# A change to a kernel

A Trainium2 kernel in raw Bass. Each change is traced through the code before it is run; then its result is given, and at the end why.

## The inputs

From the reference program:

~~~python
D_MODEL = 1024
BATCH = 1
SEQ = 1024
DEPTH = 1
DEC_BATCH = 8
DEC_SEQ = 1
PAST_LEN = 1024
PAGE_SIZE = 128
MIX_WIDTH = D_MODEL
HEAD_DIM = 64
CONV_A_WIDTH = MIX_WIDTH // 4
CONV_A_KERNEL = 31
H_DELTA = (3 * MIX_WIDTH) // (8 * HEAD_DIM)
H_FOX = (3 * MIX_WIDTH) // (8 * HEAD_DIM)
DELTA_WIDTH = H_DELTA * HEAD_DIM
FOX_WIDTH = H_FOX * HEAD_DIM
SHORT_CONV = 4
DELTA_CHUNK = 64
Q_BLOCK = 128
FORGET_BIAS_INIT = 2.0
D_FF = ((-(-8 * D_MODEL // 3) + 255) // 256) * 256
SPLITS = [
    CONV_A_WIDTH,
    2 * CONV_A_WIDTH,
    2 * CONV_A_WIDTH + 3 * DELTA_WIDTH,
    2 * CONV_A_WIDTH + 4 * DELTA_WIDTH,
    2 * CONV_A_WIDTH + 4 * DELTA_WIDTH + H_DELTA,
    2 * CONV_A_WIDTH + 4 * DELTA_WIDTH + 2 * H_DELTA,
    2 * CONV_A_WIDTH + 4 * DELTA_WIDTH + 2 * H_DELTA + 3 * FOX_WIDTH,
]
N_IN = SPLITS[-1] + H_FOX
kernel_name = 'hymba_conformer_gdn_fox_step'
~~~

The reference program's inputs, by name, type and shape:

~~~text
x_prompt: float32 [1, 1024, 1024]
x_sample: float32 [8, 1, 1024]
cache_k: float32 [1, 80, 128, 6, 64]
cache_v: float32 [1, 80, 128, 6, 64]
cache_logf: float32 [1, 80, 128, 6]
page_table: int32 [8, 8]
state_conv_a: float32 [1, 8, 30, 256]
state_conv_b: float32 [1, 8, 3, 1152]
state_delta: float32 [1, 8, 6, 64, 64]
w_in: float32 [1, 1024, 3218]
conv_a_w: float32 [1, 31, 256]
conv_a_b: float32 [1, 256]
ln_a_g: float32 [1, 256]
ln_a_b: float32 [1, 256]
conv_b_w: float32 [1, 4, 1152]
a_log: float32 [1, 6]
dt_bias: float32 [1, 6]
norm_b_g: float32 [1, 64]
f_bias: float32 [1, 6]
w_out: float32 [1, 1024, 1024]
g_pre_mix: float32 [1, 1024]
g_post_mix: float32 [1, 1024]
g_pre_ffn: float32 [1, 1024]
g_post_ffn: float32 [1, 1024]
w_gate: float32 [1, 1024, 2816]
w_up: float32 [1, 1024, 2816]
w_down: float32 [1, 2816, 1024]
~~~

## The kernel

This version passes the check below. Parts that the changes do not touch are left out, as marked.

~~~python
from contextlib import ExitStack
import concourse.bass as bass
import numpy as np
from concourse import mybir
F32 = mybir.dt.float32
F32R = mybir.dt.float32r
I32 = mybir.dt.int32
ALU = mybir.AluOpType
ACT = mybir.ActivationFunctionType
AX_X = mybir.AxisListType.X
P = 128
D = 1024
SEQ = 1024
NS = 8
T = SEQ + NS
KD = D // P
NG = 3
# ... lines 18 to 22 left out
PAIRS = H // 2
# ... lines 24 to 29 left out
NC = SEQ // P
# ... lines 31 to 40 left out
NPROJ = FIRST_TILES + QC_TILES
T_A, T_GATE, T_QB, T_KB, T_VB, T_Z, T_QC, T_KC = 0, 2, 4, 7, 10, 13, 16, 19
NEG = -1e30
SCALE = HD ** -0.5
RMS_EPS = 1e-6
LN_EPS = 1e-5
G_PRE_MIX, G_POST_MIX, G_PRE_FFN, G_POST_FFN, CONV_A_B, LN_G, LN_B, CONV_A_W = 0, 8, 16, 24, 32, 34, 36, 38
# ... lines 48 to 53 left out
O_PROJ = O_VTOK + 9 * NV * 4 + 24
O_H = O_PROJ + NPROJ * T * 4
O_W = O_H + 2 * KD * T * 4
O_END = 229344
COLS = KD * T * 4
# ... lines 59 to 72 left out
def semaphores(nc, ctx, *names):
    got = [nc.alloc_semaphore(n) for n in names]
    ctx.own.extend(got)
    return got
def constants(nc, m):
    off = O_CONST
    def put(name, shape, dt=F32):
        nonlocal off
        t = nc.alloc_sbuf_tensor_at(name, shape, dt, offset=off)
        n = 4
        for s in shape[1:]:
            n *= s
        off += (n + 31) // 32 * 32
        return t
# ... lines 87 to 96 left out
    m.causal = put("causal", [P, P])
# ... lines 98 to 115 left out
    at = nc.alloc_sbuf_tensor_at
    m.fs_logf = at("fs_logf", [P, NS, NPAGE, H], F32, offset=O_FOX)
    m.fs_s = at("fs_s", [P, NS, NPAGE, H], F32, offset=O_FOX + NS * NPAGE * H * 4)
# ... lines 119 to 122 left out
    off = past + 288
# ... lines 124 to 133 left out
    at = nc.alloc_sbuf_tensor_at
# ... lines 135 to 147 left out
    at = nc.alloc_sbuf_tensor_at
# ... lines 149 to 174 left out
def load_bias(eng, m, h, to, signal):
    line = m.c_dram[h * NC:(h + 1) * NC].rearrange("t p -> (t p)").unsqueeze(0)
    eng.dma_start(to[:], line.to_broadcast([P, SEQ])).then_inc(signal, 16)
class RowNorm:
    def __init__(self, nc, ctx, tag, off):
        at = nc.alloc_sbuf_tensor_at
        self.sums, self.mean, self.root, self.work = [
            at(f"{tag}_{t}", [P, NC + 1], F32, offset=off + n * 64) for n, t in enumerate(("sums", "mean", "root", "work"))]
        self.squared, self.with_eps, self.rooted, self.inverted, self.chain = semaphores(
            nc, ctx, *[f"{tag}_{n}" for n in ("squared", "with_eps", "rooted", "inverted", "chain")])
        self.steps = 0
    def square(self, act, src, junk, c, n):
        act.activation(junk, src, ACT.Square, accum_out=self.sums[0:n, c:c + 1]).then_inc(self.squared, 1)
# ... lines 188 to 232 left out
        at = nc.alloc_sbuf_tensor_at
        self.raw = [at(f"{tag}_raw{s}", [P, KD, P], F32, offset=off + s * 4096) for s in range(2)]
        self.lo = [at(f"{tag}_wlo{s}", [P, KD, P], F32R, offset=off + s * 4096) for s in range(2)]
        self.hi = [at(f"{tag}_whi{s}", [P, KD, P], F32R, offset=off + 8192 + s * 4096) for s in range(2)]
        self.end = off + 16384
def load_norm_rows(nc, m, h_hi, h_lo):
    with Phase(nc) as ctx:
        at = nc.alloc_sbuf_tensor_at
# ... lines 241 to 243 left out
        off = O_PROJ
# ... lines 245 to 258 left out
        ps = ctx.enter_context(nc.psum_tensor("ps_rows", [P, 4, 512], F32))
        (ident_in, g_in, const_in, params_in, gate_cols_in, w_hi_cut, w_lo_cut, scaled, turned, hi_done, lo_done, multiplied, copied,
         cleared, cols_turned, cols_done, warm, next_cut) = semaphores(
# ... lines 262 to 264 left out
        x_in = semaphores(nc, ctx, *[f"x_in{n}" for n in range(4)])
        w_in = semaphores(nc, ctx, *[f"wv_in{k}" for k in range(KD)])
        w = m.w_in[0].rearrange("(k p) n -> p k n", p=P)
        with nc.Block() as block:
# ... lines 269 to 363 left out
            def _(dve):
                def scale(c):
# ... lines 366 to 442 left out
def project_and_convolve(nc, m, h_hi, h_lo, begun):
    with Phase(nc) as ctx:
        at = nc.alloc_sbuf_tensor_at
# ... lines 446 to 493 left out
        in_a.at = of_tile(T_A) + 4608
# ... lines 495 to 522 left out
        (w_hi, w_lo, multiplied, act_out, conv_links, b_conv, b_raw, silu_done, squared, u_done, zeroed, a_conv,
         a_samples, b_samples, states_in, sum_rooted, a_squared, a_rooted,
         a_inverted, a_centred, a_scaled, filled, emptied_dve, emptied_act, chain, stored, a_stored, b_stored) = semaphores(
# ... lines 526 to 530 left out
        picks_set, sel_in, sel_cut, ones_cut, inv_cut = semaphores(
            nc, ctx, *["pc_" + n for n in ("picks_set", "sel_in", "sel_cut", "ones_cut", "inv_cut")])
        k_stored = semaphores(nc, ctx, *[f"pc_k_stored{b0}" for b0 in range(2)])
        args, exps, ones, logs, gates_done, later_summed, own_done, k_own_stored, gates_stored, head_cut = semaphores(
            nc, ctx, *["gt_" + n for n in ("args", "exps", "ones", "logs", "done", "later_summed", "own_done", "k_own_stored", "stored", "head_cut")])
        cum_exps, beta_exp_done = semaphores(nc, ctx, "gt_cum_exps", "gt_beta_exp")
        (first_kept, first_argued, first_decayed, first_scaled, first_q_exp, first_qd, first_lower, first_qk, first_chosen,
         first_t_done) = semaphores(nc, ctx, *["d0_" + n for n in (
# ... lines 539 to 544 left out
        flat = lambda t: t.rearrange("p b g h -> p (b g h)")
# ... lines 546 to 583 left out
        with nc.Block() as block:
# ... lines 585 to 798 left out
            def _(act):
# ... lines 800 to 814 left out
                def silu(j):
                    act.wait_ge(b_conv, j + 1)
                    act.activation(m.proj[:, T_QB + j], m.proj[:, T_QB + j], ACT.Silu).then_inc(silu_done, 1)
                    if j < 6:
# ... lines 819 to 823 left out
                        act.activation(sq[j % 2][:], m.proj[:, T_QB + j], ACT.Square).then_inc(squared, 1)
# ... lines 825 to 847 left out
                act.activation(rate[:], m.rows6[:, H:2 * H], ACT.Exp).then_inc(exps, 1)
                act.activation(b[:], raw_gates[:, :, H:2 * H], ACT.Exp, scale=-1.0).then_inc(exps, 1)
                act.wait_ge(args, 1)
                act.activation(e[:], ww[:], ACT.Exp, scale=-1.0).then_inc(exps, 1)
# ... lines 852 to 857 left out
                for s in range(1, N):
# ... lines 859 to 880 left out
                    if s == 8:
                        act.copy(flat(m.fs_logf[:]), empty("page_bias")[:, 0:NS * NPAGE * H]).then_inc(emptied_act, 1)
# ... lines 883 to 894 left out
                    if s == 16:
                        act.activation(m.exps[:].rearrange("p k c n -> p (k c n)"), empty("cums")[:, 0:3 * NC * H],
                                       ACT.Exp).then_inc(cum_exps, 1)
                        act.mul(neg_c[:], empty("c_sum")[:, 0:NC * H].rearrange("p (t h) -> p h t", h=H), -1.0 / SCALE).then_inc(
                            emptied_act, 1)
                    if s == 17:
                        act.mul(m.fs_q_rows[:], empty("own_q")[0:NS, 0:DW], SCALE).then_inc(emptied_act, 1)
# ... lines 902 to 911 left out
                    if s == 19:
                        act.activation(root_a[:], empty("a_sums")[0:NG * 32, 0:TG], ACT.Sqrt, scale=1.0 / CA,
                                       bias=m.eps[0:NG * 32, 1:2]).then_inc(a_rooted, 1)
                        out_rows(2, 0)
                        act.wait_ge(first_argued, 1)
                        act.activation(m.d_decay0[:], m.d_decay0[:], ACT.Exp).then_inc(first_decayed, 1)
                        act.activation(m.d_qd0[:], m.first_rows[:, 0], ACT.Exp).then_inc(first_q_exp, 1)
# ... lines 919 to 925 left out
                    if s == 21:
                        act.copy(m.fs_own_all[:], empty("own")[:, 0:NS * H]).then_inc(emptied_act, 1)
                        act.wait_ge(a_scaled, 2 * NG)
                        for j in range(2):
                            act.activation(m.yT[:, j], gate[:, j], ACT.Silu, scale=m.cols_a[:, LN_G + j:LN_G + j + 1],
                                           bias=m.cols_a[:, LN_B + j:LN_B + j + 1])
# ... lines 932 to 934 left out
            def _(dve):
# ... lines 936 to 938 left out
                done = [0]
# ... lines 940 to 962 left out
                def conv(s):
# ... lines 964 to 971 left out
                    dve.tensor_copy(raw_b[:, j], ps[:, 2, SEQ - KB + 1 - 2 * TG:TG]).then_inc(b_raw, 1)
# ... lines 973 to 1021 left out
                dve.sem_inc(args, 1)
                dve.wait_ge(exps, 3)
                step(dve.tensor_scalar(ww[:], e[:], 1.0, None, ALU.add))
                dve.sem_inc(ones, 1)
# ... lines 1026 to 1036 left out
                dve.sem_inc(gates_done, 1)
# ... lines 1038 to 1044 left out
                for s in range(1, N):
# ... lines 1046 to 1061 left out
                    if s == 18:
                        for g in range(NG):
# ... lines 1064 to 1070 left out
                            dve.sem_inc(emptied_dve, 1)
                    if s == 20:
                        for g in range(NG):
# ... lines 1074 to 1078 left out
                            dve.sem_inc(emptied_dve, 1)
# ... lines 1080 to 1117 left out
                    elif s in (16, 17):
                        tap_some(4)
                        assert s == 16 or done[0] == 2 * KA, done
# ... lines 1121 to 1127 left out
                    if s == 7:
                        dve.memset(later[:, :, NPAGE - 1], 0.0).then_inc(later_summed, 1)
                        dve.wait_ge(m.logf_in, 16 * NS * NPAGE)
                        for g in reversed(range(NPAGE - 1)):
                            dve.wait_ge(later_summed, NPAGE - 1 - g)
                            dve.tensor_tensor(later[:, :, g], later[:, :, g + 1], m.fs_logf[:, :, g + 1], ALU.add).then_inc(
# ... lines 1134 to 1153 left out
                    if s == 21:
                        dve.wait_ge(first_scaled, 1)
                        dve.wait_ge(multiplied, s)
                        for n in range(2):
# ... lines 1158 to 1164 left out
                            dve.sem_inc(emptied_dve, 1)
# ... lines 1166 to 1168 left out
def delta_rule(nc, m):
    with Phase(nc) as ctx:
        at = nc.alloc_sbuf_tensor_at
        W = 2 * PAIRS * HD
        spaces = [[O_H + KD * T * 4, O_W], [m.d_far, O_TAIL_KV], [m.d_near, O_PROJ + T_QB * T * 4]]
        def put(name, shape, dt=F32):
            n = 4
            for d in shape[1:]:
                n *= d
            n = (n + 31) // 32 * 32
            space = next(s for s in spaces if s[0] + n <= s[1])
            t = at("dl_" + name, shape, dt, offset=space[0])
            space[0] += n
            return t
        tile = [P, 2 * PAIRS, HD]
        lt = [m.d_lt0] + [put(f"lt{n}", tile) for n in range(1, 3)]
# ... lines 1185 to 1191 stand in the diff
        kd = [put(f"kd{n}", tile) for n in range(2)]
        ke = put("ke", tile)
        vb = put("vb", tile)
        u = put("u", tile)
        neg_w = put("neg_w", tile)
# ... lines 1197 to 1202 stand in the diff
        stage = (4, 5)
        update, out = 6, 7
        half = lambda e: slice(e * HD, (e + 1) * HD)
        LEVELS = 5
        PIECES = ((0, 3), (3, 6), (6, 8))
        pair_up = [(n, e) for n in range(2 * PAIRS) for e in range(2)]
        names = ("state_zero", "negated", "qd_ready", "diff_added", "gram_done", "rows_done", "uw_done", "ws_done", "s_done",
                 "o_done", "q_spread", "q_exp_done", "decay_done", "u_copied", "w_copied", "o_copied", "q_copied",
                 "beta_decayed", "lt_done", "qk_done", "ke_done", "kd_done", "vb_done", "v_new_done", "s_added", "keys_used",
                 "first_masked", "tt_init", "q_zeroed", "q_high", "q_low")
        (state_zero, negated, qd_ready, diff_added, gram_done, rows_done, uw_done, ws_done, s_done,
# ... lines 1214 to 1219 stand in the diff
        keys_in = semaphores(nc, ctx, *[f"dl_keys_in{p}" for p in range(3)])
        scored = semaphores(nc, ctx, *[f"dl_scored{p}" for p in range(3)])
        tokens = lambda c, n: slice(c * P + n // PAIRS * HD, c * P + n // PAIRS * HD + HD)
        of_level = lambda c, lv: c // 2 * LEVELS + lv
        of_turn = lambda c, lv: c // 2 * LEVELS + lv + 1
# ... lines 1225 to 1227 left out
        with nc.Block() as block:
            @block.sync
            def _(sp):
                def load(b, p):
                    pages = [sp.value_load(m.pages[0:1, b * NPAGE + g:b * NPAGE + g + 1], min_val=0, max_val=NPHYS - 1)
                             for g in range(*PIECES[p])]
                    if b > 0:
                        sp.wait_ge(scored[p], b)
# ... lines 1236 to 1238 left out
                for b in range(NS):
                    for p in range(3):
                        load(b, p)
                        if p == 1 and b + 2 < NC:
# ... lines 1243 to 1249 stand in the diff
            @block.scalar
            def _(act):
                def copy_x(c, lv):
                    s = c % 2
                    act.wait_ge(x_done[s], of_level(c, lv))
# ... lines 1255 to 1260 left out
                def query_decay(c):
# ... lines 1262 to 1264 left out
                    act.activation(qd[c % 4][:], rows[c % 2][:, 0], ACT.Exp).then_inc(q_exp_done, 1)
                def exponents(c):
                    act.wait_ge(diff_added, c + 1)
                    for n in range(2 * PAIRS):
                        last = act.activation(decay[:, n], decay[:, n], ACT.Exp, bias=neg_cums[:, c, n:n + 1])
                    last.then_inc(decay_done, 1)
# ... lines 1271 to 1288 left out
                act.sem_inc(decay_done, 1)
                act.sem_inc(q_exp_done, 1)
                act.mul(neg_cums[:], m.cums[:], -1.0).then_inc(negated, 1)
# ... lines 1292 to 1294 left out
                for new, lo, hi, done in rounds():
# ... lines 1296 to 1299 left out
                    if new is not None:
                        exponents(new)
                    if lo is not None:
                        copy_query(lo)
                        copy_x(lo, 2)
                    if hi is not None:
# ... lines 1306 to 1311 stand in the diff
                        copy_w(hi)
                    if new is not None:
                        query_decay(new)
                    if hi is not None:
                        copy_u(hi)
            @block.gpsimd
            def _(pool):
# ... lines 1319 to 1345 left out
                def decay_queries(c):
                    pool.wait_ge(q_exp_done, c + 1)
                    q = m.proj[:, T_QB:T_QB + PAIRS, c * P:(c + 1) * P].rearrange("p i (b t) -> p b i t", b=2)
# ... lines 1349 to 1351 left out
                pool.sem_inc(diff_added, 1)
                pool.sem_inc(beta_decayed, 1)
                pool.sem_inc(first_masked, 1)
                pool.sem_inc(tt_init, 1)
                pool.sem_inc(qd_ready, 1)
                pool.memset(m.state[:], 0.0).then_inc(state_zero, 1)
                keep(1)
                for new, lo, hi, done in rounds():
# ... lines 1360 to 1369 left out
                    if new is not None and new + 1 < NC:
                        keep(new + 1)
                    if lo is not None:
# ... lines 1373 to 1378 stand in the diff
                chosen = lambda lv: m.levels[:, lv].bitcast(I32).unsqueeze(1).broadcast_to(tile)
                flat = lambda c, k: tt[c % 3][:, k].rearrange("p n t -> p (n t)")
                dve.sem_inc(qk_done, 1)
                dve.sem_inc(lt_done, 1)
                dve.sem_inc(t_turned[0], 1)
# ... lines 1384 to 1386 left out
                def turn_first(c):
                    dve.wait_ge(tt_init, c + 1)
                    dve.transpose(flat(c, 0), flat(c, 1)).then_inc(t_turned[c % 2], 1)
                def take_level(c, lv):
                    s = c % 2
                    dve.wait_ge(tt_done[s], of_level(c, lv))
                    dve.wait_ge(t_turned[s], of_turn(c, lv - 1))
                    if lv == LEVELS:
                        dve.copy_predicated(tt[c % 3][:, 1], chosen(lv), heads(2 * s + 1)).then_inc(t_added[s], 1)
                        return
                    dve.copy_predicated(tt[c % 3][:, 0], chosen(lv), heads(2 * s)).then_inc(t_added[s], 1)
                def turn_t(c, lv):
                    dve.wait_ge(t_added[c % 2], of_level(c, lv))
                    dve.transpose(flat(c, 1), flat(c, 0)).then_inc(t_turned[c % 2], 1)
                def score(b, p):
# ... lines 1402 to 1404 left out
                    dve.tensor_reduce(m.fs_s[:, b, g0:g1].rearrange("p g h -> p (g h)"),
                                      keys.rearrange("p g (h d) -> p (g h) d", h=H), AX_X, ALU.add).then_inc(scored[p], 1)
# ... lines 1407 to 1414 left out
                def new_state(c, b):
                    n = 2 * c + b
                    dve.wait_ge(s_done, n + 1)
# ... lines 1418 to 1427 left out
                def new_lower(c):
                    dve.wait_ge(gram_done, c + 1)
                    dve.wait_ge(beta_decayed, c + 1)
                    if c >= 3:
                        dve.wait_ge(x_done[(c - 3) % 2], of_level(c - 3, LEVELS))
# ... lines 1433 to 1452 left out
                def decay_keys(c):
                    dve.wait_ge(rows_done, c + 1)
                    if c >= 2:
                        dve.wait_ge(s_done, 2 * (c - 2) + 2)
                    dve.tensor_tensor(kd[c % 2][:], heads(stage[0]), over_t(m.exps[:, 1, c]), ALU.mult).then_inc(
                        kd_done, 1)
                for new, lo, hi, done in rounds():
                    if done is not None:
                        new_values(done, 0)
# ... lines 1462 to 1465 left out
                    if done is not None:
                        new_state(done, 0)
# ... lines 1468 to 1474 left out
                    if done is not None:
                        new_values(done, 1)
# ... lines 1477 to 1489 left out
                        turn_first(new)
                    if lo is not None:
                        score(lo, 0)
# ... lines 1493 to 1498 stand in the diff
            @block.tensor
            def _(pe):
                def lower_times_t(c, lv):
# ... lines 1502 to 1504 left out
                    else:
                        pe.wait_ge(t_added[s], of_level(c, lv - 1))
# ... lines 1507 to 1510 left out
                def next_t(c, lv):
                    s = c % 2
                    pe.wait_ge(x_copied[s], of_level(c, lv))
                    pe.wait_ge(t_turned[s], of_turn(c, lv - 1))
                    if lv == LEVELS:
                        pe.wait_ge(q_copied, c + 1)
                    for n, e in pair_up:
                        if lv < LEVELS:
# ... lines 1519 to 1529 left out
                def gram(c):
# ... lines 1531 to 1536 left out
                    for n, e in pair_up:
                        i = n % PAIRS
                        into = ps[half(e), stage[n // PAIRS], i * P:(i + 1) * P].rearrange("p (k t) -> p k t", k=2)
                        last = pe.matmul(into, m.proj[half(e), T_KB + i, tokens(c, n)],
                                         m.proj[half(e), T_QB + i:T_KB + i + 1:T_KB - T_QB, tokens(c, n)], start=True,
                                         stop=True)
                    last.then_inc(gram_done, 1)
                def turn_rows(c):
# ... lines 1545 to 1549 left out
                    for bank, t in zip(stage, (T_KB, T_VB)):
                        for n, e in pair_up:
                            last = pe.matmul(heads(bank)[half(e), n], m.proj[half(e), t + n % PAIRS, tokens(c, n)],
                                             m.ident[half(e), half(e)], start=True, stop=True)
                    last.then_inc(rows_done, 1)
                def values_and_keys(c):
                    pe.wait_ge(t_added[c % 2], of_level(c, LEVELS))
# ... lines 1557 to 1586 left out
                def from_values(c, b):
                    pe.wait_ge(v_new_done, 2 * c + b + 1)
                    for i in range(PAIRS):
# ... lines 1590 to 1592 left out
                        if i == PAIRS - 1:
                            last.then_inc(s_done, 1)
# ... lines 1595 to 1599 left out
                pe.sem_inc(gram_done, 1)
                for new, lo, hi, done in rounds():
# ... lines 1602 to 1609 left out
                    if done is not None:
                        from_state(done, 0)
# ... lines 1612 to 1615 left out
                    if done is not None:
                        from_values(done, 0)
# ... lines 1618 to 1623 left out
                    if done is not None:
                        from_state(done, 1)
# ... lines 1626 to 1630 left out
                    if lo is not None:
                        lower_times_t(lo, 3)
                    if done is not None:
# ... lines 1634 to 1639 stand in the diff
    with Phase(nc) as ctx:
        at = nc.alloc_sbuf_tensor_at
        off = O_H + KD * T * 4
# ... lines 1643 to 1648 left out
        def put(name, shape, dt=F32):
            nonlocal off
            t = at("at_" + name, shape, dt, offset=off)
            n = 4
            for d in shape[1:]:
                n *= d
            off += (n + 31) // 32 * 32
            return t
        second_bias = [put(f"bias1_{e}", [P, SEQ]) for e in range(2)]
# ... lines 1658 to 1665 stand in the diff
        third_bias = [put(f"bias2_{e}", [P, SEQ]) for e in range(2)]
        bias = (m.first_bias, second_bias, third_bias)
        off = shared
# ... lines 1669 to 1676 left out
        off = O_TAIL_KV + 2 * SEQ * 4
# ... lines 1678 to 1682 left out
        off = O_FOX - 2560
# ... lines 1684 to 1695 left out
        sq = at("at_sq", [P, PAIRS, SEQ], F32, offset=O_PROJ + 2 * KV_BYTES)
        pt = [at(f"at_pt{s}", [P, 2 * NC, P], F32, offset=O_PROJ + 3 * KV_BYTES + s * 2 * NC * P * 4) for s in range(2)]
        assert 3 * KV_BYTES + 4 * NC * P * 4 <= T_Z * T * 4
        ps = m.ps
# ... lines 1700 to 1702 left out
        half = lambda e: slice(e * HD, (e + 1) * HD)
        flat = lambda t: t.rearrange("p b g h -> p (b g h)")
        last_chunk = slice(T - P, T)
        wide = lambda g: slice(g * 512, (g + 1) * 512)
        (s_done, masked, maxed, exp_done, filled, emptied_dve, emptied_act, pv_done, y_done, p_padded, sample_mixed,
         qkv_copied, inv_done) = semaphores(
             nc, ctx, *["at_" + n for n in (
                 "s_done", "masked", "maxed", "exp_done", "filled", "emptied_dve", "emptied_act", "pv_done", "y_done",
                 "p_padded", "sample_mixed", "qkv_copied", "inv_done")])
        (states_in, ab_ready, keys_ready, logf_added, peaked, diag_done, shifted, p_done, den_summed, dx_used, decayed,
         stored, squared, small_ready, rooted, inverted, hl_zeroed, hi_done, chain, topped, den_chain, gated) = semaphores(
             nc, ctx, *["as_" + n for n in (
                 "states_in", "ab_ready", "keys_ready", "logf_added", "peaked", "diag_done", "shifted", "p_done",
                 "den_summed", "dx_used", "decayed", "stored", "squared", "small_ready", "rooted", "inverted", "hl_zeroed",
                 "hi_done", "chain", "topped", "den_chain", "gated")])
        values_in = semaphores(nc, ctx, *[f"as_values_in{s}" for s in range(2)])
        out_in = semaphores(nc, ctx, *[f"at_out_in{k}" for k in out_late])
        out_landed = {**{k: m.o_in[k] for k in m.o_early}, **dict(zip(out_late, out_in))}
        out_done, first_y_hi = semaphores(nc, ctx, "at_out_done", "at_first_y_hi")
        bias_in = [m.first_bias_in] + semaphores(nc, ctx, "at_bias_in1", "at_bias_in2")
        opening = [("v",), ("ab",)]
        plan = {u: [] for u in range(U)}
# ... lines 1725 to 1785 left out
        with nc.Block() as block:
            @block.sync
            def _(sp):
# ... lines 1789 to 1821 left out
                sp.wait_ge(s_done, 4 * NC)
# ... lines 1823 to 1827 left out
            def _(pool):
                def masks(u):
                    j, i = units[u]
                    if i == NC - 1:
                        pool.wait_ge(bias_in[j], 32)
                    for e in range(2):
                        if i < NC - 1:
                            pool.wait_ge(maxed, 2 * (u - 1) + e + 1)
                        diag = bias[j][e][:, i * P:(i + 1) * P]
                        pool.tensor_tensor(diag, diag, m.causal[:], ALU.add).then_inc(masked, 1)
                def beside(what):
# ... lines 1839 to 1846 left out
                    elif what[0] == "norm":
                        i, g = what[1:]
                        wait_emptied(pool, what)
                        part = m.yT[:, 2 + i, wide(g)]
                        pool.tensor_tensor(part, part, m.proj[:, T_Z + i, wide(g)], ALU.mult).then_inc(gated, 1)
                    elif what[0] == "norm_last":
# ... lines 1853 to 1860 stand in the diff
                    pool.tensor_tensor(keys[:, c], k_cols, ab_all[:, :, c], ALU.mult).then_inc(keys_ready, 1)
                masks(1)
                pool.memset(m.fs_p_wide[:, NS * NPAGE * H:], 0.0).then_inc(p_padded, 1)
                pool.wait_ge(logf_added, 1)
                for s in range(2):
                    pool.memset(hl[s][:].bitcast(F32), 0.0).then_inc(hl_zeroed, 1)
                for u in range(U):
                    if u + 2 < U:
                        masks(u + 2)
# ... lines 1870 to 1872 left out
            def _(pe):
                def scores(u):
                    j, i = units[u]
                    if u >= 1:
                        pe.wait_ge(maxed, 2 * u)
                    n = (i + 1) * P
                    for b in range(0, n, 512):
                        w = min(512, n - b)
                        for e in range(2):
                            mm = pe.matmul(scores_of(e)[:, b:b + w], m.proj[half(e), T_QC + j, i * P:(i + 1) * P],
                                           m.proj[half(e), T_KC + j, b:b + w], start=True, stop=True)
                            if b + w == n:
                                mm.then_inc(s_done, 1)
                def fill(n):
# ... lines 1887 to 1890 left out
                    if kind == "turn":
                        u, b0, b1 = what[1:]
                        blocks = units[u][1] + 1
                        pe.wait_ge(exp_done, 2 * u + (b1 - 1) // blocks + 1)
# ... lines 1895 to 1956 left out
                    elif kind == "tot":
                        j, g = what[1:]
                        pe.wait_ge(inv_done, 2 * j + 2 - g)
                        for k in range(HALF):
                            u = units.index((j, HALF * g + k))
                            last = pe.transpose(bank[0:2, k * P:(k + 1) * P], total[:, u], m.ident[:])
# ... lines 1963 to 2004 left out
                def sample_out(blocks):
                    for k in blocks:
# ... lines 2007 to 2010 left out
                        pe.wait_ge(out_landed[k], 16)
                        for g in range(4):
                            last = pe.matmul(ps[g * 32:g * 32 + NS, 3, 0:QUARTER], m.yT[:, k, SEQ:T],
# ... lines 2014 to 2020 stand in the diff
                    if u + 1 < U:
                        scores(u + 1)
                    for n in of_step[u]:
# ... lines 2024 to 2026 left out
                    if U - 4 <= u < U - 1:
                        sample_out(((1, 0), (2, 4), (3,))[u - U + 4])
                values(U - 1)
# ... lines 2030 to 2041 left out
            def _(act):
                def exponents(u, e):
                    w = (units[u][1] + 1) * P
                    act.wait_ge(maxed, 2 * u + e + 1)
                    act.activation(x[u % 2][e][:, 0:w], x[u % 2][e][:, 0:w], ACT.Exp, bias=neg_max[:, u, e:e + 1], scale=-1.0,
                                   accum_out=total[:, u, e:e + 1]).then_inc(exp_done, 1)
                def empty(n):
# ... lines 2049 to 2060 left out
                    elif kind == "o":
                        cols = slice(SEQ + NS // 2 * what[1], SEQ + NS // 2 * (what[1] + 1))
# ... lines 2063 to 2084 left out
                def beside(what):
                    if what[0] == "top":
                        act.wait_ge(shifted, 2)
                        act.activation(flat(m.fs_p[:]), flat(m.fs_s[:]), ACT.Exp).then_inc(p_done, 1)
                        act.activation(m.fs_own_all[:], m.fs_own_all[:], ACT.Exp).then_inc(p_done, 1)
                    elif what[0] == "square":
                        act.wait_ge(qkv_copied, 1)
                        act.activation(sq[:, what[1]], m.yT[:, 2 + what[1], 0:SEQ], ACT.Square).then_inc(squared, 1)
# ... lines 2093 to 2095 left out
                        act.activation(sq_last[:], m.yT[:, 2:2 + PAIRS, last_chunk], ACT.Square).then_inc(squared, 1)
                    elif what[0] == "root":
                        act.wait_ge(small_ready, PAIRS + 1)
                        act.activation(small[:, 1], small[:, 0], ACT.Sqrt).then_inc(rooted, 1)
# ... lines 2100 to 2109 stand in the diff
                    for k in range(3):
                        for n in ahead[k]:
                            if items[n][0] in HL:
# ... lines 2113 to 2115 left out
                        if k < 2 and u + 1 < U:
                            exponents(u + 1, k)
                    for what in plan[u]:
                        beside(what)
                    if u == U - 4:
# ... lines 2121 to 2123 left out
                    if u == U - 3:
# ... lines 2125 to 2128 left out
            def _(dve):
                step = Chain(dve, chain)
                den_step = Chain(dve, den_chain)
                def shift(u, e):
                    j, i = units[u]
                    dve.wait_ge(s_done, 2 * u + e + 1)
                    dve.wait_ge(masked, 2 * u + e + 1)
                    if u >= 2:
                        wait_filled(dve, items[turns[u - 2][-1]])
                    w = (i + 1) * P
                    dve.tensor_tensor_reduce(x[u % 2][e][:, 0:w], scores_of(e)[:, 0:w], bias[j][e][:, 0:w], -SCALE, 3e38,
                                             ALU.add, ALU.min, neg_max[:, u, e:e + 1]).then_inc(maxed, 1)
# ... lines 2141 to 2144 left out
                def mix_samples():
# ... lines 2146 to 2149 left out
                    for e in range(2):
# ... lines 2151 to 2154 left out
                        mixed(dve.tensor_tensor(m.yT[half(e), 5:8, SEQ:T], taken[half(e), :, :, e], of_heads(m.fs_den),
                                                ALU.mult))
                def empty(n):
# ... lines 2158 to 2167 left out
                    elif kind == "top":
                        dve.tensor_tensor(m.fs_s[:], m.fs_s[:], bank[:, 0:N].rearrange("p (b h) -> p b h", b=NS).unsqueeze(
# ... lines 2170 to 2172 left out
                        dve.sem_inc(emptied_dve, 1)
# ... lines 2174 to 2188 left out
                    elif kind == "sums":
# ... lines 2190 to 2197 left out
                        dve.sem_inc(emptied_dve, 1)
# ... lines 2199 to 2217 left out
                    else:
                        part = m.yT[:, 2:2 + PAIRS, SEQ:T]
# ... lines 2220 to 2222 left out
                def beside(what):
# ... lines 2224 to 2228 left out
                    elif kind == "recip":
                        j, g = what[1:]
                        u = NC * j + HALF * (1 - g)
                        dve.wait_ge(exp_done, 2 * (u + HALF))
                        dve.reciprocal(total[:, u:u + HALF], total[:, u:u + HALF]).then_inc(inv_done, 1)
                    elif kind == "inverse":
# ... lines 2235 to 2242 stand in the diff
                dve.tensor_tensor(peak[:], peak[:], m.fs_own_all[:], ALU.max).then_inc(peaked, 1)
                for u in range(U):
                    mine = [n for n in of_step[u] if not by_act[n]]
                    ahead = [], mine[:1], mine[1:]
                    for k in range(3):
                        for n in ahead[k]:
                            empty(n)
                        if k < 2 and u + 1 < U:
                            shift(u + 1, k)
# ... lines 2252 to 2255 left out
                    if u == U - 3:
# ... lines 2257 to 2261 left out
                    if u == U - 2:
# ... lines 2263 to 2265 left out
                finish(U - 1)
                for n in last_items:
                    empty(n)
def mix_and_feed(nc, m):
    with Phase(nc) as ctx:
        at = nc.alloc_sbuf_tensor_at
# ... lines 2272 to 2284 left out
        near, next_to, mid, far = O_PROJ, O_PROJ + COLS, O_PROJ + 2 * COLS, O_H + COLS
# ... lines 2286 to 2293 left out
        h2 = at("h2", [P, KD, T], F32, offset=O_H)
        h2_lo = at("h2_lo", [P, KD, T], F32R, offset=O_H)
# ... lines 2296 to 2310 left out
        off = near + 8 * STAT + 8192
# ... lines 2312 to 2326 left out
        assert far + 6 * BLOCK + 8256 <= O_END and mid + 16384 + 8256 <= O_H and 512 + 8192 <= 9472
# ... lines 2328 to 2358 left out
        ps = m.ps
# ... lines 2360 to 2410 left out
        (mix_g_in, ff_g_in, y_hi_cut, y_lo_cut, mixed, scaled, x1_done, h_done, turned, h2_done,
         own_hi_cut, own_lo_cut, t13_done, tail_done, t2_done, t4_done, moving_hi, moving_lo, b22_lo_cut) = semaphores(
# ... lines 2413 to 2416 left out
        x_in = semaphores(nc, ctx, *[f"mo_x_in{s}" for s in range(2)])
        x1_stored = semaphores(nc, ctx, *[f"mo_x1_stored{s}" for s in range(2)])
        s_taken, s_x_in, s_scaled, s_x1_done, s_x1_stored, s_h_done, s_turned, s_h2_done = semaphores(
            nc, ctx, *["mo_s_" + n for n in ("taken", "x_in", "scaled", "x1_done", "x1_stored", "h_done", "turned", "h2_done")])
        early_summed = nc.alloc_semaphore("ff_early_summed")
        (sum_ready, w_hi_cut, w_lo_cut, multiplied, s1_done, u2_done, u3_done, c11_gated, c11_hidden, c22_done, c21_done,
         c12_done, gated, hidden, step_hi, step_lo, down_done, added, end_turned, end_scaled, sums_set, summed_pool,
         summed_dve, stored, t_summed, t_stored, s3_done, s2_done, s1_sum_done, s4_done, last_hi_cut, last_lo_cut, copied,
         u3_summed, c22_summed) = semaphores(
# ... lines 2426 to 2431 left out
        w_in = semaphores(nc, ctx, "ff_w_in0", "ff_w_in1")
        hid_stored = semaphores(nc, ctx, "ff_hid_stored0", "ff_hid_stored1")
        step_in = semaphores(nc, ctx, *[f"ff_step_in{s}" for s in range(4)])
        block_in = semaphores(nc, ctx, *[f"ff_block_in{s}" for s in range(8)])
        pass_in = semaphores(nc, ctx, *[f"ff_pass_in{s}" for s in range(8)])
        x1_in = semaphores(nc, ctx, *[f"ff_x1_in{c}" for c in range(tiles)])
# ... lines 2438 to 2456 left out
        with nc.Block() as block:
            @block.sync
            def _(sp):
# ... lines 2460 to 2505 left out
                for p in range(1, tiles):
# ... lines 2507 to 2512 left out
                    if p == 2:
                        sp.wait_ge(s_x1_done, 1)
                        sp.dma_start(m.x1_dram[SEQ:T], sample_x[:]).then_inc(s_x1_stored, 16)
# ... lines 2516 to 2563 left out
            def _(pool):
# ... lines 2565 to 2611 left out
                for u in range(NF):
# ... lines 2613 to 2615 left out
                    if u % 2 == 1:
                        i = u // 2
                        for n, (done, f, a) in enumerate(((c22_done, 1, 1), (c21_done, 1, 0), (c12_done, 0, 1))):
                            pool.wait_ge(done, u + 1)
# ... lines 2620 to 2630 left out
            def _(act):
# ... lines 2632 to 2664 left out
                def gate_rest(u, n):
                    done, f, a = ((c22_done, 1, 1), (c21_done, 1, 0), (c12_done, 0, 1))[n]
                    act.wait_ge(done, u + 1)
# ... lines 2668 to 2801 left out
                act.activation(end.root[:, c0:c0 + count], end.sums[:, c0:c0 + count], ACT.Sqrt, bias=end_eps[:],
                               scale=1.0 / D).then_inc(end.rooted, 1)
            @block.vector
            def _(dve):
# ... lines 2806 to 2931 left out
                def scale(t):
# ... lines 2933 to 3275 left out
def program(nc, m):
    at = nc.alloc_sbuf_tensor_at
# ... lines 3278 to 3281 left out
    m.rows_dram = nc.dram_tensor("delta_rows", [2, 2, NC, 2 * PAIRS * HD], F32).ap()
    m.rows_stored = nc.alloc_semaphore("delta_rows_stored")
    m.rows_in = [nc.alloc_semaphore(f"delta_rows_in{s}") for s in range(2)]
# ... lines 3285 to 3290 stand in the diff
    fox_sample_tensors(nc, m)
    output_weights(nc, m)
    h_hi = at("h_hi", [P, KD, T], F32R, offset=O_H)
    h_lo = at("h_lo", [P, KD, T], F32R, offset=O_H + COLS)
    begun = load_norm_rows(nc, m, h_hi, h_lo)
    m.proj = at("proj", [P, NPROJ, T], F32, offset=O_PROJ)
    m.yT = at("yT", [P, KD, T], F32, offset=O_H)
# ... lines 3298 to 3300 left out
        m.ps = both.enter_context(nc.psum_tensor("am_ps", [P, 8, 512], F32))
# ... lines 3302 to 3346 left out
_OUTS = [(1, SEQ, D), (NS, 1, D), (1, 1, SEQ, H, HD), (1, 1, SEQ, H, HD), (1, 1, SEQ, H), (1, 1, KA - 1, CA),
# ... lines 3348 to 3370 left out
~~~

## The check

Each version is built for the chip and then run in the instruction-level simulator with its race detector on. The run must end, and the outputs must be finite and agree with the reference within bounds. A version can fail by a data race, a semaphore race, a deadlock, NaN or inf, wrong values, a read of memory that it has not written, or a refusal by the build. The simulator fills memory that was never written with NaN and refuses most reads of bytes that still belong to an earlier tile. The race detector takes semaphore waits and drains, with what follows from them, as order. Queue order serves between TensorE's matmuls and transposes, except in the row-tile case below; on another engine it does not order a compute instruction's write after an earlier compute instruction's read, whatever the distance. It also counts as data races, when nothing orders them, two engines on one PSUM bank and 32-partition quadrant, reads included; two matmuls from different row tiles of one tiling mode into one bank and quadrant; and two Pool instructions in which different Q7 cores both read or both write the same 16 partitions, the cores being counted from each operand's start partition. A wait on an engine's compute instruction covers its earlier compute instructions. Most reads of SBUF or PSUM bytes last written under another tensor's name are refused, padding included.

## Change 1, to the kernel above

~~~diff
--- before.py
+++ after.py
@@ -1185,7 +1185,6 @@
         tt = [m.d_tt0] + [put(f"tt{s}", [P, 2, 2 * PAIRS, HD]) for s in range(1, 3)]
         x = [put(f"x{s}", tile) for s in range(2)]
         decay = put("decay", tile)
-        neg_cums = put("neg_cums", [P, NC, 2 * PAIRS])
         beta_decay = put("beta_decay", tile)
         qk = [m.d_qk0] + [put(f"qk{n}", tile) for n in range(1, 4)]
         qd = [m.d_qd0] + [put(f"qd{n}", tile) for n in range(1, 4)]
@@ -1197,6 +1196,7 @@
         v_new = put("v_new", [P, PAIRS, HD])
         q_rows = put("q_rows", [P, DW])
         q_hl = put("q_hl", [P, DW], F32R)
+        neg_cums = put("neg_cums", [P, NC, 2 * PAIRS])
         rows = [m.first_rows, m.d_second_rows]
         ps = ctx.enter_context(nc.psum_tensor("dl_ps", [P, 8, 512], F32))
         heads = lambda b: ps[:, b, 0:W].rearrange("p (n t) -> p n t", n=2 * PAIRS)
@@ -1214,6 +1214,9 @@
          o_done, q_spread, q_exp_done, decay_done, u_copied, w_copied, o_copied, q_copied,
          beta_decayed, lt_done, qk_done, ke_done, kd_done, vb_done, v_new_done, s_added, keys_used,
          first_masked, tt_init, q_zeroed, q_high, q_low) = semaphores(nc, ctx, *["dl_" + n for n in names])
+        bias_masked, first_scored, first_maxed, first_exps, logf_added = semaphores(
+            nc, ctx, *["dl_" + n for n in ("bias_masked", "first_scored", "first_maxed", "first_exps", "logf_added")])
+        first_scores = lambda e: ps[:, 2 * e:2 * e + 2].rearrange("p b n -> p (b n)")
         slot_names = ("x_done", "tt_done", "x_copied", "t_added", "t_turned")
         x_done, tt_done, x_copied, t_added, t_turned = [
             semaphores(nc, ctx, *[f"dl_{n}{s}" for s in range(2)]) for n in slot_names]
@@ -1243,7 +1246,7 @@
                             sp.wait_ge(q_exp_done, b + 1)
                             sp.wait_ge(beta_decayed, b + 1)
                             load_rows(sp, m, b + 2, rows[b % 2], m.rows_in[b % 2])
-                for p in range(3):
+                for p in range(2):
                     sp.wait_ge(scored[p], NS)
                 for e in range(2):
                     load_bias(sp, m, e, m.first_bias[e], m.first_bias_in)
@@ -1306,6 +1309,11 @@
                         copy_x(hi, 5)
                     if lo is not None:
                         copy_x(lo, 3)
+                    if done == NC - 1:
+                        for e in range(2):
+                            act.wait_ge(first_maxed, e + 1)
+                            act.activation(m.first_x[e][:], m.first_x[e][:], ACT.Exp, bias=m.neg_max[:, 0, e:e + 1], scale=-1.0,
+                                           accum_out=m.total[:, 0, e:e + 1]).then_inc(first_exps, 1)
                     if done is not None:
                         copy_out(done)
                     if hi is not None:
@@ -1373,6 +1381,14 @@
                         multiply_keys(lo, 2)
                     if new is not None:
                         decay_queries(new)
+                pool.wait_ge(m.first_bias_in, 32)
+                for e in range(2):
+                    diag = m.first_bias[e][:, SEQ - P:SEQ]
+                    pool.tensor_tensor(diag, diag, m.causal[:], ALU.add).then_inc(bias_masked, 1)
+                for p in range(3):
+                    pool.wait_ge(scored[p], NS)
+                pool.tensor_tensor(m.fs_s[:].rearrange("p b g h -> p (b g h)"), m.fs_s[:].rearrange("p b g h -> p (b g h)"),
+                                   m.fs_logf[:].rearrange("p b g h -> p (b g h)"), ALU.add).then_inc(logf_added, 1)
             @block.vector
             def _(dve):
                 over_t = lambda v: v.unsqueeze(2).broadcast_to(tile)
@@ -1493,6 +1509,12 @@
                         take_level(lo, 3)
                     if done is not None:
                         new_state(done, 1)
+                    if done == NC - 2:
+                        for e in range(2):
+                            dve.wait_ge(first_scored, e + 1)
+                            dve.wait_ge(bias_masked, e + 1)
+                            dve.tensor_tensor_reduce(m.first_x[e][:], first_scores(e), m.first_bias[e][:], -SCALE, 3e38,
+                                                     ALU.add, ALU.min, m.neg_max[:, 0, e:e + 1]).then_inc(first_maxed, 1)
                     if lo is not None:
                         turn_t(lo, 3)
                         score(lo, 1)
@@ -1634,6 +1656,14 @@
                         from_values(done, 1)
                     if lo is not None:
                         next_t(lo, 3)
+                    if hi == NC - 1:
+                        pe.wait_ge(t_added[hi % 2], of_level(hi, LEVELS))
+                        for b in range(0, SEQ, 512):
+                            for e in range(2):
+                                last = pe.matmul(first_scores(e)[:, b:b + 512], m.proj[half(e), T_QC, SEQ - P:SEQ],
+                                                 m.proj[half(e), T_KC, b:b + 512], start=True, stop=True)
+                                if b + 512 == SEQ:
+                                    last.then_inc(first_scored, 1)
                     if hi is not None:
                         values_and_keys(hi)
 def attend(nc, m):
@@ -1658,8 +1688,9 @@
         x = [[put(f"x{s}_{e}", [P, SEQ]) for e in range(2)] for s in range(2)]
         units = [(j, i) for j in range(PAIRS) for i in reversed(range(NC))]
         U = len(units)
-        neg_max = put("neg_max", [P, U, 2])
-        total = put("total", [P, U, 2])
+        x[0] = m.first_x
+        neg_max, total = m.neg_max, m.total
+        off += 2 * U * 8
         rows = put("rows", [P, DW])
         assert off <= O_H + KD * T * 4 + KD * D * 4 + 4096, off
         shared = off
@@ -1853,8 +1884,8 @@
                         wait_emptied(pool, what)
                         part = m.yT[:, 2:2 + PAIRS, SEQ:T]
                         pool.tensor_tensor(part, part, m.proj[:, T_Z:T_Z + PAIRS, SEQ:T], ALU.mult).then_inc(gated, 1)
-                masks(0)
-                pool.tensor_tensor(flat(m.fs_s[:]), flat(m.fs_s[:]), flat(m.fs_logf[:]), ALU.add).then_inc(logf_added, 1)
+                pool.sem_inc(masked, 2)
+                pool.sem_inc(logf_added, 1)
                 wait_emptied(pool, ("ab",))
                 k_cols = qkv[:, PAIRS:2 * PAIRS].rearrange("p m b -> p b m")
                 for c in range(2):
@@ -2014,7 +2045,7 @@
                                              out_raw[k][:, g * QUARTER:(g + 1) * QUARTER], start=(k == OUT_ORDER[0]),
                                              stop=(k == OUT_ORDER[-1]), skip_group_check=True)
                         last.then_inc(out_done, 1)
-                scores(0)
+                pe.sem_inc(s_done, 2)
                 for n in range(len(opening)):
                     fill(n)
                 for u in range(U):
@@ -2100,10 +2131,9 @@
                 act.copy(qkv[:], m.proj[:, T_QB:T_QB + 3 * PAIRS, SEQ:T]).then_inc(qkv_copied, 1)
                 act.mul(ab[:, H:2 * H], m.gates[0:NS, NC, 2 * H:3 * H], -1.0).then_inc(ab_ready, 1)
                 act.activation(ab[:, 0:H], m.gates[0:NS, NC, H:2 * H], ACT.Exp).then_inc(ab_ready, 1)
-                exponents(0, 0)
+                act.sem_inc(exp_done, 2)
                 empty(0)
                 empty(1)
-                exponents(0, 1)
                 for u in range(U):
                     mine = [n for n in of_step[u] if by_act[n] or items[n][0] in HL]
                     ahead = mine[:1], mine[1:2], mine[2:]
@@ -2235,8 +2265,7 @@
                         inverse_root(dve, step, small, rooted).then_inc(inverted, 1)
                     elif kind == "mix":
                         mix_samples()
-                for e in range(2):
-                    shift(0, e)
+                dve.sem_inc(maxed, 2)
                 dve.wait_ge(logf_added, 1)
                 den_step(dve.tensor_reduce(peak[:].rearrange("p (b h) -> p b h", b=NS),
                                            m.fs_s[:].rearrange("p b g h -> p b h g"), AX_X, ALU.max))
@@ -3285,6 +3314,9 @@
     m.final_state_stored = nc.alloc_semaphore("final_state_stored")
     m.first_bias = [at(f"first_bias{e}", [P, SEQ], F32, offset=O_TAIL_KV + e * SEQ * 4) for e in range(2)]
     m.first_bias_in = nc.alloc_semaphore("first_bias_in")
+    m.first_x = [at(f"first_x{e}", [P, SEQ], F32, offset=O_H + COLS + (2 + e) * SEQ * 4) for e in range(2)]
+    m.neg_max = at("neg_max", [P, PAIRS * NC, 2], F32, offset=O_H + COLS + 6 * SEQ * 4)
+    m.total = at("total", [P, PAIRS * NC, 2], F32, offset=O_H + COLS + 6 * SEQ * 4 + PAIRS * NC * 8)
     constants(nc, m)
     m.vtok = at("vtok", [P, NC + 1, NV], F32, offset=O_VTOK)
     first_delta_tensors(nc, m)
~~~

### Trace

1. The hunks in order.
   - `neg_cums` (192 B) moves to the end of the `put` list.
   - Five semaphores and `first_scores(e)` (banks 2e, 2e+1 of `dl_ps`) are added.
   - SP waits for `scored[0..1]` instead of all three before the bias DMA.
   - Scalar gets two Exp on `first_x` when `done == NC - 1`.
   - Pool gets two mask adds and the `fs_s += fs_logf` add after its loop.
   - Vector gets two `tensor_tensor_reduce` when `done == NC - 2`.
   - Tensor gets four matmuls when `hi == NC - 1`.
   - `attend` takes `x[0]`, `neg_max` and `total` from `m`, and its unit-0 work becomes `sem_inc`.
   - `program` places `first_x`, `neg_max` and `total`.

2. Placement in bytes from O_H+COLS. Space 0 holds COLS = 8·1032·4 = 33024.
   - A tile is 6·64·4 = 1536. lt1, lt2 take 0–3072; tt1 3072–6144; tt2 6144–9216; x0 9216–10752; x1 10752–12288.
   - decay 12288–13824, beta_decay 13824–15360, qk1..3 15360–19968, qd1..3 19968–24576, kd0 24576–26112, kd1 to 27648, ke 29184, vb 30720, u 32256.
   - neg_w would end at 33792, so it goes on to a later space. v_new (768) ends at exactly 33024 and fits.
   - With `neg_cums` formerly at 13824, v_new would have ended at 33216 and had to leave. The later spaces thus lose a 768 B tenant and gain 192 B, so the `next(...)` still finds room.

3. Overlaps. `first_x[0]` = 8192–12288 covers the tail of tt2, x0 and x1. `first_x[1]` = 12288–16384 covers decay, beta_decay and part of qk1. `neg_max` = 24576–24768 and `total` = 24768–24960 lie in kd0. Chunk 7 uses tt[7%3]=tt1, lt1, qk[3] at 18432, qd[3] at 23040–24576 and kd1. None of these is covered. Without the `neg_cums` move, qd3 would have reached 24768 and been hit.

4. Is every old reader finished before Vector writes `first_x`? The generator `rounds()` is left out. The calls suggest new, lo, hi, done one chunk apart, so done = 6 goes with hi = 7.
   - x1 is read last by `next_t(7,5)`. Its `tt_done` is waited on by `take_level(7,5)`, whose `t_added[1]` reaches 3·5+5 = 20. Tensor waits for that before the new matmuls, and Vector waits for `first_scored`.
   - tt2 (chunk 5) and qk1 (chunk 5) have Tensor readers earlier in the stream, covered by the same wait.
   - beta_decay is read in `new_lower(7)` on Vector itself. Its order cannot rest on the Vector queue. The level chain of chunk 7 consumes its product through Tensor, and `first_scored` brings that back. The exact `lt_done` and `qk_done` waits are left out.

5. kd0 under `neg_max`: chunk 6 reads it in `from_values(6,1)`. The hunk sits after `new_state(done, 1)`, which has `dve.wait_ge(s_done, n + 1)` with n = 13, hence 14. That covers the read. Scalar writes `total` only after `first_maxed`, which follows the same wait.

6. PSUM. The four matmuls write bank 0 (e=0, b=0), bank 2 (e=1), bank 1 (e=0, b=512, inc to 1), bank 3 (inc to 2). Each is 512 fp32 columns, one bank. Vector reads 0,1 after count 1 while Tensor may write bank 3: different banks.
   - Banks 2, 3 held chunk 7's chain. `take_level(7,5)` has read `heads(3)`, and `t_added` 20 was waited on.
   - Banks 0, 1 held chunk 6's chain. Its last level was awaited before `values_and_keys(6)`. If u and w of chunk 6 used these banks, `from_values(6,1)` waited for `v_new_done` 14, whose producer consumes both.
   - The row-tile change e=0 against earlier e=1 writes in the upper quadrants is ordered by the same semaphores.

7. Does `values_and_keys(7)`, issued immediately after, overwrite banks 2, 3 before Vector has read them? Its output banks are in the left-out lines 1557–1586. If they were 2s and 2s+1, this would be a race, since no printed line orders Tensor after `first_maxed`. The stage pair 4, 5 is equally possible. This stays open.

8. Deadlock. Vector in that round blocks on `first_scored` and `bias_masked`. Tensor's matmuls need only `take_level(7,5)`. The Vector tail after the hunk prints only lo work, so that call lies before it. `bias_masked` needs Pool out of its loop; its printed tail serves lo and new. It also needs `first_bias_in` 32, for which SP waits on `scored[0]` and `scored[1]` = 8. `score(7,0)` and `score(7,1)` are issued in the lo = 7 round, one earlier. Pool masks before it waits for `scored[2]`, so no circle forms even if `score(7,2)` comes late. Scalar's Exp waits for `first_maxed` from the previous round.

9. Dropped `scored[2]` wait. The pieces are 3, 3 and 2 pages of 1536 B per partition. If the keys lie in page order from O_TAIL_KV, pieces 0 and 1 fill 0–9216. The two biases take 0–8192, below piece 2. The keys' placement itself is left out; the numbers fit the narrower wait.

10. The Pool adds. The first bias column block 896–1024 is masked after both DMAs (32). `fs_s` is added after all three `scored` reach 8, so Vector's writes are complete. Operands are in SBUF, start at partition 0, and keep one core per partition group. Vector's reduce takes one PSUM input and one SBUF input, which is legal.

11. Operands of the matmuls: proj tiles 19 and 22 lie above `O_PROJ + T_QB * T * 4`, where space 2 ends, so the scratch does not cover them. Scalar's Exp reads `first_x` and `neg_max` under the names Vector wrote.

12. `attend`. `x[0]` bytes at 8192 match the old `put` result if the left-out lines before `second_bias` allocate nothing, and `off += 2 * U * 8` = 384 matches two [P,24,2] tensors. Counts: `masked` 2, `s_done` 2, `maxed` 2, `exp_done` 2 and `logf_added` 1 equal the removed increments, so `scores(1)` waiting for `maxed` 2 and `shift(1,e)` for 3, 4 stand. The removed `bias_in[0]` wait is replaced by Pool's wait for 32 in the earlier phase. `second_bias` at 0–8192 does not touch `first_x`.

13. Weighing. Byte placement, counts and the wait chains agree with chunk 7's slots to the byte. The riskiest new access is `first_x` and `neg_max` over live delta tiles, closed by `pe.wait_ge(t_added[hi % 2], of_level(hi, LEVELS))` and `new_state(done, 1)`. The one open doubt is the output banks of `values_and_keys(7)`, which would give a PSUM race. No printed line shows a fault, so the forecast is a pass.

Verdict before the run: it passes the check (chance of passing: 74 in 100).

### Result

The version passed the check. It also gave the right result on a Trainium2 chip.

## Why change 1 passed

A near version read memory that it had not written, or went out of bounds:

~~~text
RuntimeError: Attempt to read data for sbuf tensor dl_qd3_4586 (id: 156) accessed memory that's potentially conflicting with
  - neg_max_53 (line 3318, 
~~~

From that version to this one:

~~~diff
--- before.py
+++ after.py
@@ -1186,5 +1186,4 @@
         x = [put(f"x{s}", tile) for s in range(2)]
         decay = put("decay", tile)
-        neg_cums = put("neg_cums", [P, NC, 2 * PAIRS])
         beta_decay = put("beta_decay", tile)
         qk = [m.d_qk0] + [put(f"qk{n}", tile) for n in range(1, 4)]
@@ -1198,4 +1197,5 @@
         q_rows = put("q_rows", [P, DW])
         q_hl = put("q_hl", [P, DW], F32R)
+        neg_cums = put("neg_cums", [P, NC, 2 * PAIRS])
         rows = [m.first_rows, m.d_second_rows]
         ps = ctx.enter_context(nc.psum_tensor("dl_ps", [P, 8, 512], F32))
~~~

The new `m.neg_max` and `m.total` sit inside the delta scratch. The reduce that writes `m.neg_max` runs at `if done == NC - 2:`, before chunk 7 is finished. Its place is O_H + COLS + 6·4096, so it covers 24576–24768 of that space, and `m.total` covers 24768–24960.

With `neg_cums` put after `q_hl`, the list gives qd3 the range 23040–24576 and kd0 24576–26112. The statistics then lie only in kd0, whose last user is chunk 6. `dve.wait_ge(s_done, n + 1)` inside `new_state(done, 1)` asks for 14 before the reduce, so that user has finished.

The near version keeps the 192-byte `neg_cums` after `decay`. Every later tile that stays in this space moves up by 192 bytes, and qd3 becomes 23232–24768. Its last 192 bytes are exactly `m.neg_max`. Chunk 7 still has to use `qd[3]`, and the message names that pair: a read of `dl_qd3` conflicting with `neg_max`.

The deciding rule comes from the check and the message: most reads of bytes last written under another tensor's name are refused. The near version was not run on a chip. There the same bytes would hold maxima in place of decayed queries, so harm is likely.

The trace in hindsight. Step 3 decided it: "Without the `neg_cums` move, qd3 would have reached 24768 and been hit" names the pair that the near version's message reports. Steps 2 and 5 supply the sums and the wait of 14 that clears kd0.

Step 11 names the wrong tiles: the printed constants give T_QC = 16 and T_KC = 19, so the matmuls read proj tiles 16 and 19, not 19 and 22. Its conclusion stands, since both lie above tile T_QB = 4, where space 2 ends.

Step 4 rested on the left-out `rounds()` and on unseen `lt_done` and `qk_done` waits. Step 6 assumed which banks chunk 6 used, step 9 guessed the key placement, and step 12 assumed that nothing unseen is allocated before `second_bias`. The pass settles for the checker the doubt of step 7: the banks written by `values_and_keys(7)` give no reported race with the reduce. It does not show which banks they are.

To carry over. When a tensor at a fixed offset is laid over a region filled by a running allocator and written before the phase ends, add up the allocator's list in bytes and check each tile under it for a later reader. A small tensor early in the list shifts every later tile that stays in its space.
